# A change to a kernel

A Trainium2 kernel in raw Bass. Each change is traced through the code before it is run; then its result is given, and at the end why.

## The inputs

From the reference program:

~~~python
D_MODEL = 2048
BATCH = 1
SEQ = 256
DEPTH = 1
DEC_BATCH = 8
DEC_SEQ = 4
PAST_LEN = 256
PAGE_SIZE = 128
GDN_HEADS = 8
GDN_DK = 128
GDN_DV = 128
GDN_CONV = 4
GDN_CHUNK = 64
GDN_QK_W = GDN_HEADS * GDN_DK
GDN_V_W = GDN_HEADS * GDN_DV
DSA_HEADS = 8
DSA_KV_HEADS = 2
DSA_HEAD_DIM = 128
IDX_HEADS = 8
IDX_DIM = 64
IDX_SCALE = IDX_HEADS ** -0.5 * IDX_DIM ** -0.5
DSA_TOPK = 256
Q_BLOCK = 128
ROPE_THETA = 500000.0
ROPE_FRACTION = 4
D_FF = 5632
FFN_CONV = 3
NORM_EPS = 1e-6
kernel_name = "hybrid_gdn_dsa_convffn_decode_step"
~~~

The reference program's inputs, by name, type and shape:

~~~text
x_prompt: float32 [1, 256, 2048]
x_sample: float32 [8, 4, 2048]
c_prompt: float32 [1, 2048]
c_sample: float32 [8, 2048]
cache_k: float32 [1, 20, 128, 2, 128]
cache_v: float32 [1, 20, 128, 2, 128]
cache_idx_k: float32 [1, 20, 128, 64]
page_table: int32 [8, 2]
state_gdn: float32 [1, 8, 8, 128, 128]
state_gdn_conv: float32 [1, 8, 3, 3072]
state_ffn_conv: float32 [1, 8, 2, 11264]
w_ada: float32 [1, 2048, 12288]
b_ada: float32 [1, 12288]
g_norm1: float32 [1, 2048]
w_in: float32 [1, 2048, 10328]
w_gdn_conv: float32 [1, 4, 3072]
a_log: float32 [1, 8]
dt_bias: float32 [1, 8]
g_gdn_norm: float32 [1, 128]
w_gdn_out: float32 [1, 1024, 2048]
w_dsa_out: float32 [1, 1024, 2048]
w_o: float32 [1, 2048, 2048]
g_norm2: float32 [1, 2048]
w_up: float32 [1, 2048, 11264]
w_ffn_conv: float32 [1, 3, 11264]
b_ffn_conv: float32 [1, 11264]
w_down: float32 [1, 5632, 2048]
g_final: float32 [2048]
~~~

## The kernel

This version passes the check below. Parts that the changes do not touch are left out, as marked.

~~~python
from contextlib import ExitStack
import numpy as np
import concourse.bass as bass
from concourse import mybir
P = 128
D_MODEL, SEQ, DB, TS = 2048, 256, 8, 4
PAGE, PAST, NPOOL = 128, 256, 20
H, DK, CONV = 8, 128, 4
QH, KV, HD = 8, 2, 128
IH, ID = 8, 64
D_FF, FCONV = 5632, 3
ROPE_THETA, EPS = 500000.0, 1e-6
# ... lines 13 to 27 left out
LC, BL = 5, 32
# ... lines 29 to 166 left out
def constants():
# ... lines 168 to 175 left out
    c["lev"] = lev[:, LC:]
    c["levc"] = np.concatenate([lev[q:q + BL, :LC, q:q + BL] for q in range(0, P, BL)])
    c["idc"] = np.concatenate([np.eye(BL)] * (P // BL)).astype(f)
    c["own"] = np.repeat(np.eye(P // BL), BL, axis=0).astype(f)
# ... lines 180 to 225 left out
CONST_SIZE = {"ident": P, "ones": P, "folds": TB * NCP, "fold1": NCP, "eps": 1, "nhalf": 1, "one": 1, "neg": P, "lev": (LV - LC) * P, "levc": LC * BL, "idc": BL, "own": P // BL, "neg_s": P, "lev_s": 2 * P, "pnm": NS,
# ... lines 227 to 230 left out
def decoder_step(nc, A, O):
# ... lines 232 to 235 left out
    with ctx:
# ... lines 237 to 248 left out
        cv, off = {}, 0
        for name, size in CONST_SIZE.items():
# ... lines 251 to 253 left out
            cv[name] = consts[:, off:off + size]
            off += size
        ident, ones = cv["ident"], cv["ones"]
        lev = cv["lev"].rearrange("p (l i) -> p l i", l=LV - LC)
        levc = cv["levc"].rearrange("p (l i) -> p l i", l=LC)
        back = cv["back"].rearrange("p (r m n) -> p r m n", r=2, m=2)
        lev_s = cv["lev_s"].rearrange("p (l i) -> p l i", l=2)
        rope = cv["rope"].rearrange("p (m n) -> p m n", m=4)
        causal = cv["causal"].rearrange("p (c k) -> p c k", c=2)
        causal_s, sel, eps_c, one_c = cv["causal_s"], cv["sel"], cv["eps"], cv["one"]
# ... lines 264 to 292 left out
        og = Place(qkv_at).take("og", [P, 2 * H, N], f32r)
# ... lines 294 to 359 left out
        sq = np_.take("sq", [P, 2, N])
# ... lines 361 to 367 left out
        bt = gp.take("bt", [P, 2, 4, P])
        btc = Place(gp.at).take("btc", [P, LC, 4, BL])
        tt = gp.take("tt", [P, 8, P])
        dec = Place(gp.at).take("dec", [P, 4, P])
        x_p = gp.take("x_p", [P, 4, P])
        x_c = x_p[:, 0, :].rearrange("p (c n) -> p c n", c=4)
        kend = gp.take("kend", [P, 4, P])
# ... lines 375 to 386 left out
        u_t = gq.take("u_t", [P, 2, P])
# ... lines 388 to 391 left out
        st_p = gq.take("st_p", [P, 2, P])
        st_fin = gq.take("st_fin", [P, 2, P])
        r_1 = gq.take("r_1", [P, 2, P])
        ttc = gq.take("ttc", [P, 8, BL])
        b_c = r_1[:, 0, :].rearrange("p (c n) -> p c n", c=4)
# ... lines 397 to 416 left out
        nv = [nv_0[:, 0, :], nv_0[:, 1, :], nv_1[:, 0, :], nv_1[:, 1, :]]
# ... lines 418 to 425 left out
        ssq = sm.take("ssq", [P, 4])
# ... lines 427 to 440 left out
        fa = Place(qkv_at)
        act_hi = fa.take("act_hi", [P, 4 * FC, N], f32r)
        act_lo = fa.take("act_lo", [P, 4 * FC, N], f32r)
        assert fa.at <= dsa_at
        fp = Place(dsa_at)
        y_g = fp.take("y_g", [P, CT, N])
        y_v = fp.take("y_v", [P, CT, N])
        ftl = fp.take("ftl", [P, 2 * FT, HI_F])
        fpt = fp.take("fpt", [P, 2 * FT, FCONV - 1])
        assert fp.at <= rows_at
        fh = Place(np_.at)
        hcx = fh.take("hcx", [P, 2 * FT, NS])
        htmp = Place(ht_at).take("htmp", [P, 2 * FT, DB])
        for q_ in (pl, gq, tp, fh):
            assert q_.at <= nc.sbuf_usable_end, (q_.at, nc.sbuf_usable_end)
        bank = [ctx.enter_context(nc.psum_tensor(f"bank{i}", [P, 512], f32)) for i in range(8)]
        hs_p = bank[2][:, :].rearrange("p (k n) -> p k n", k=KT)
        def sem(name):
            return ctx.enter_context(nc.semaphore(name))
        raw_in = [sem(f"raw_in{i}") for i in range(RAW)]
        raw_free = [sem(f"raw_free{i}") for i in range(RAW)]
        hi_ready = sem("hi_ready")
        lo_ready = sem("lo_ready")
        ring_free = sem("ring_free")
        cond_cp = sem("cond_cp")
        cond_done = sem("cond_done")
        grp_free = [sem(f"grp_free{i}") for i in range(4)]
        act_in = sem("act_in")
        const_in, out_done = sem("const_in"), sem("out_done")
        x_back = [sem("x_back0"), sem("x_back1")]
        c_ready = sem("c_ready")
        sq_ready, sq_used, ssq_ready, rs_ready = sem("sq_ready"), sem("sq_used"), sem("ssq_ready"), sem("rs_ready")
        xr_ready, sq_sum = sem("xr_ready"), sem("sq_sum")
        h_t, h_hi_ready, h_lo_ready = sem("h_t"), sem("h_hi_ready"), sem("h_lo_ready")
        hs_t, hs_hi, hs_lo = sem("hs_t"), sem("hs_hi"), sem("hs_lo")
        conv_w, conv_y, conv_used = sem("conv_w"), sem("conv_y"), sem("conv_used")
# ... lines 477 to 483 stand in the diff
        g_pe = lambda u, what: len(g_steps) * u + g_steps.index(what) + 1
        q_steps = ["kt", "vt", "x0", "dt0", "x1", "dt1", "kss", "", "", "", "kt2", "u", "oc", "ss"] + 7 * [""] + ["ot"]
        q_pe = lambda s, what, n=0: len(q_steps) * s + q_steps.index(what) + 1 + n
        ada_free, pd_done, mix_part, mix_cast = sem("ada_free"), sem("pd_done"), sem("mix_part"), sem("mix_cast")
        X = {n: sem("dsa_" + n) for n in (
            "load raw rot rotb rotd v l8 iwt iwd sw idx rel acc iqm sidx srel ssc newk ikl kvl vt vtd clr qm "
            "s m p pn pt ptm pts o on ot end").split()}
        g_sig, mix_done = sem("g_sig"), sem("mix_done")
        x_done = sem("x_done")
        tap_done, y_done, sil_done = sem("tap_done"), sem("y_done"), sem("sil_done")
        act_done, act_hi_done, act_ready, down_done = sem("act_done"), sem("act_hi_done"), sem("act_ready"), sem("down_done")
        hist_z = sem("hist_z")
        y_ready, parked, bias_done = sem("y_ready"), sem("parked"), sem("bias_done")
        early_done, early_in = sem("early_done"), [sem(f"early_in{i}") for i in range(RAW_E)]
        E_BANK = (0, 2, 6)
        used = [0] * 4
        gbase = {}
        for name, groups, sets in (("in", N_IN, 2), ("go", KT // CT, 4), ("wo", KT // CT, 3),
                                   ("up0", 16, 2), ("dn0", 8, 2), ("up1", 16, 2), ("dn1", 8, 2), ("up2", 12, 2), ("dn2", 8, 2)):
            gbase[name] = list(used)
            for s_ in range(sets):
                used[(s_ + (name in ("go", "wo"))) % sets] += (groups - s_ + sets - 1) // sets
        def grp(name, sets, g, i=0, per=0):
            if name in ("go", "wo"):
                return (g + 1) % sets, gbase[name][(g + 1) % sets] + g // sets
            return g % sets, gbase[name][g % sets] + g // sets + i * (per // sets)
        stretches, uses = [], [0] * RAW
        for first, end, size in ((0, BASE["in"], RAW), (BASE["in"], BASE["in"] + 4 * N_IN, RAW_I), (BASE["mix"], BASE["mix"] + NFILL, RAW_M), (BASE["go"], NSLOTS, RAW)):
            stretches.append((first, end, size, list(uses)))
            for s_ in range(end - first):
                uses[s_ % size] += 1
        def raw_at(name, j, i=0, per=0):
            if name == "early":
                return j % RAW_E, j // RAW_E
            s_ = BASE[name] + j
            first, _, size, before = next(t for t in stretches if t[0] <= s_ < t[1])
# ... lines 520 to 555 left out
        def turned_tiles(m):
            n = TURNED[m]
            if n == 0:
                return ikk[0:ID, :].unsqueeze(1), 1
# ... lines 560 to 568 left out
        SMALL = slice(ID, ID + P)
# ... lines 570 to 573 left out
        def _(sp):
# ... lines 575 to 601 left out
            def gather_kv(k):
# ... lines 603 to 605 left out
                sp.dma_start(v_c[:, b, g, :],
                              A["cv"][ds(pid, 1), :, :].rearrange("s p n -> (s p) n")).then_inc(X["kvl"], 16)
# ... lines 608 to 618 left out
            for n, (first, end, size, before) in enumerate(stretches):
                if n == 0:
                    for what in FIRST:
# ... lines 622 to 626 left out
                        if what in (("ada1", 2), ("ada1", 4)):
                            k0, done = (0, x_back[0]) if what[1] == 2 else (KT // 2, x_back[1])
                            sp.dma_start(x[:, k0:k0 + KT // 2, :].rearrange("p k n -> p (k n)"),
                                         A["x"][:, k0 * N:(k0 + KT // 2) * N]).then_inc(done, 16)
# ... lines 631 to 693 left out
            sp.wait_ge(G["spout"], 16 * NPAIR)
# ... lines 695 to 697 left out
        def _(pool):
# ... lines 699 to 703 left out
            def lo(name, j, i=0, per=0):
# ... lines 705 to 707 left out
                cols = SMALL if small(name, j) else slice(0, CT * P)
# ... lines 709 to 717 left out
            def root_of_mean(out, sums, done):
# ... lines 719 to 721 left out
                nc.gpsimd.tensor_tensor(out, out, cv["nhalf"].to_broadcast(out.shape), ALU.pow).then_inc(done, 1)
            for p in range(NPOS):
                if pair_at(p) and pair_at(p)[0] and pair_at(p)[1] == 3:
                    pool.wait_ge(G["rs"], pair_at(p)[0])
                    root_of_mean(rsq[:, :], ssq[:, :], G["root"])
                if quad_at(p) and quad_at(p)[1] == 15:
                    pool.wait_ge(Q["rs"], quad_at(p)[0] + 1)
                    root_of_mean(rsq_s[:, :], ssq_s[:, :], Q["root"])
# ... lines 730 to 732 left out
                if p == NPOS - NTAIL + 1:
                    pool.wait_ge(G["rs"], NPAIR)
                    root_of_mean(rsq[:, :], ssq[:, :], G["root"])
# ... lines 736 to 740 left out
        def _(act):
# ... lines 742 to 766 left out
            def squares_of(n, i, s_, tile_done=None, before=0):
# ... lines 768 to 770 left out
                A_(sq[:, s_, :], x[:, ds(i * 2 + s_, 1), :].rearrange("p k n -> p (k n)"),
# ... lines 772 to 791 left out
            def tiles_round():
                for k in range(KT):
                    if k in (0, 4):
                        act.wait_ge(hs_t, 5 + k // 4)
                        ks = slice(0, 4) if k == 0 else slice(4, KT)
# ... lines 797 to 859 left out
            def first_squares(m):
                for t in (0, 4):
                    A_(sqp_2[m][:, t:t + 4, :], qkv[:, 8 * m + t:8 * m + t + 4, 0:SEQ], ACT.Square)
                A_(sqs[:, 8 * m:8 * m + 8, :], qkv[:, 8 * m:8 * m + 8, SEQ:], ACT.Square).then_inc(G["sq"], 1)
            def first_norms():
                act.wait_ge(G["ssq"], 4)
# ... lines 866 to 869 left out
                A_(tb[:, T_C, :], ln_t[:, 1, :], ACT.Exp, scale=-0.5).then_inc(G["ln"], 1)
# ... lines 871 to 957 left out
            for n in range(1, N_IN + 1):
# ... lines 959 to 997 left out
                if n in (4, 5):
                    for s_ in range(4):
                        m = 8 * (n - 4) + 2 * s_
                        relu_unit(m)
                        relu_unit(m + 1)
                        if s_ < 3:
                            hi_in(j + 1 + s_)
                        if s_ == 0 and n - 1 in TURNED:
                            turn_copy(n - 1)
                    continue
                if 0 <= u < UNITS:
                    probs(u)
                hi_in(j + 1)
                if n - 1 in TURNED:
                    turn_copy(n - 1)
                if KV <= u < UNITS:
                    probs_t(u)
                hi_in(j + 2)
                if n == 7:
                    for s_ in range(2):
                        act.wait_ge(X["sidx"], s_ + 1)
                        A_(rel_s[:, s_, :], bank[6 + s_][:, 0:L_S], ACT.Relu).then_inc(X["srel"], 1)
                if n == U_0:
                    act.wait_ge(X["clr"], 1)
                    act.dma_start(ccx[:, :, 0:HI_S], A["gdn_hist"].rearrange("p (t n) -> p t n", t=QKV_T)).then_inc(const_in, 16)
                if N_QKV <= n - 1 < N_IN - 1:
                    silu_tiles(n - 1)
                hi_in(j + 3)
                if n == N_IN - 4:
                    act.wait_ge(G["rq"], 1)
                    state_load(0, 0)
                    state_load(0, 1)
                if n == N_IN - 4:
                    early_gates()
                if n in (N_IN - 4, N_IN - 3):
                    first_squares(n - N_IN + 4)
                if n == N_IN - 1:
# ... lines 1035 to 1041 stand in the diff
                act.sem_inc(G["rs"], 1)
            def pair_store(u):
                act.dma_start(O["state_p"][2 * u:2 * u + 2, :, :].rearrange("h p n -> p h n"), st_fin[:, :, :]).then_inc(G["spout"], 16)
            def pair_round(u):
                act.wait_ge(G["og"], u + 1)
                A_(og[:, 2 * u:2 * u + 2, 0:SEQ], z[:, 2 * u:2 * u + 2, 0:SEQ], ACT.Copy).then_inc(G["oh"], 1)
            def pair_act(u, k):
# ... lines 1049 to 1054 stand in the diff
                    if l == 0:
                        act.wait_ge(G["bt"], 3 * u + 2)
                    if l < LC:
                        A_(x_p[:, 0, :], bank[3][:, 0:4 * BL], ACT.Copy).then_inc(G["xs"], 1)
                    elif l == LC:
                        for q in HALVES:
                            qs = slice(q, q + P // 2)
                            last = A_(x_p[qs, :, qs], bank[3][qs, :].rearrange("p (c n) -> p c n", c=4)[:, :, qs], ACT.Copy)
                        last.then_inc(G["xs"], 1)
                    else:
                        A_(x_p[:, :, :].rearrange("p c n -> p (c n)"), bank[3][:, :], ACT.Copy).then_inc(G["xs"], 1)
                if k in (16, 19):
# ... lines 1067 to 1074 stand in the diff
                    pair_round(u - 1)
            def quad_act(s, k):
                if k == 0:
                    act.wait_ge(Q["e"], s + 1)
                    A_(e_s[:, :], e_s[:, :], ACT.Exp).then_inc(Q["dec"], 1)
                if k == 1 and s:
                    act.wait_ge(sout[1], 32)
                    state_load(s, 1)
                if k in (2, 4):
                    act.wait_ge(Q["pe"], q_pe(s, f"x{k // 2 - 1}"))
                    A_(x_s[:, :], bank[7][:, 2 * P:3 * P], ACT.Copy).then_inc(Q["xs"], 1)
                if k == 11:
                    act.wait_ge(Q["pe"], q_pe(s, "u"))
                    A_(u_s[:, :], bank[7][:, 0:P], ACT.Copy).then_inc(Q["us"], 1)
                if k == 13:
                    act.wait_ge(Q["o"], s + 1)
                    A_(junk[:, :], o_s[:, :], ACT.Square, scale=t_q(T_C, s), accum_out=ssq_s[:, :])
                    act.drain()
                    act.sem_inc(Q["rs"], 1)
                if k == 14 and s == 0:
                    quad_tiles(1)
                if k in (15, 17, 19, 21):
                    state_store(s, (k - 15) // 2)
                if k in (16, 18):
                    act.wait_ge(sout[k // 2 - 8], 16 * (2 * s + 1))
                    state_load(s, 2 + k // 2 - 8)
                if k == 20 and s == 0:
                    act.wait_ge(sout[0], 32)
                    state_load(1, 0)
            def gate_tiles(j):
                what, m, _ = D_GROUPS[D_LAST[j]]
                if what == "ds":
                    return
                wait_fill(act, j)
                to = pd if what == "gd" else sg
                for c in range(CT):
                    last = A_(to[:, CT * m + c, :], bank[c][:, 0:N], ACT.Sigmoid)
                last.then_inc(g_sig, 1)
            quad_tiles(0)
            for p in range(NPOS):
# ... lines 1115 to 1118 left out
                if quad_at(p - 1) and quad_at(p - 1)[1] == QST - 1:
                    s = quad_at(p - 1)[0]
                    act.wait_ge(Q["og"], s + 1)
                    A_(og[:, 4 * s:4 * s + 4, SEQ:], z[:, 4 * s:4 * s + 4, SEQ:], ACT.Copy).then_inc(Q["oh"], 1)
                if p == NPOS - NTAIL:
                    pair_norm(NPAIR - 1)
# ... lines 1125 to 1226 left out
        def _(dve):
# ... lines 1228 to 1235 left out
            def cond_bias(n):
# ... lines 1237 to 1239 left out
                T_(ada[:, k:k + CT, :], bank[4 + q][:, CT * P:CT * P + CT * NCP].rearrange("p (c n) -> p c n", c=CT)[:, :, 0:NC],
                   vec[:, V_BADA + k:V_BADA + k + CT].unsqueeze(2).to_broadcast([P, CT, NC]), ALU.add).then_inc(bias_done, 1)
                if q:
                    dve.drain()
                    STT(amul[:, k - KT:k - KT + CT, :], ada[:, k:k + CT, :], 1.0,
                        vec[:, V_G1 + k - KT:V_G1 + k - KT + CT].unsqueeze(2).to_broadcast([P, CT, NC]), ALU.add, ALU.mult).then_inc(h_t, 1)
# ... lines 1246 to 1251 left out
            def scale_x(q):
                xq = x[:, 4 * q:4 * q + 4, :]
                T_(xq, xq, bank[7][:, 0:N].unsqueeze(1).to_broadcast([P, 4, N]), ALU.mult).then_inc(xr_ready, 1)
# ... lines 1255 to 1260 left out
            of_b = lambda a: a.unsqueeze(2).to_broadcast([P, 4, TS, DB])
            def samples(b):
                k = slice(4 * b, 4 * b + 4)
# ... lines 1264 to 1267 left out
            def lo_samples(b):
                k = slice(4 * b, 4 * b + 4)
# ... lines 1270 to 1308 left out
            of_b16 = lambda a: a.unsqueeze(2).to_broadcast([P, KT, TS, DB])
            def second_scale():
                STT(amul[:, :, :], ada[:, 4 * KT:5 * KT, :], 1.0, vec[:, V_G2:V_G2 + KT].unsqueeze(2).to_broadcast([P, KT, NC]), ALU.add, ALU.mult)
                dve.drain()
            def second_samples(ks, count):
                T_(hs_p[:, ks, :], hs[:, ks, :], bank[7][:, SEQ:N].unsqueeze(1).to_broadcast([P, count, NS]), ALU.mult)
                dve.drain()
                sh = ada[:, 3 * KT + ks.start:3 * KT + ks.stop, 1:NC].unsqueeze(2).to_broadcast([P, count, TS, DB])
# ... lines 1317 to 1324 left out
            def second_norm():
                ka, kb = slice(0, 4), slice(4, KT)
# ... lines 1327 to 1347 left out
            bc4 = lambda a, s: a.to_broadcast(s)
            def cos_part(n):
# ... lines 1350 to 1353 left out
                pr = slice(0, tiles.shape[0])
# ... lines 1355 to 1362 left out
            def sin_part(n):
# ... lines 1364 to 1366 left out
                pr = slice(0, turn_end(m))
# ... lines 1368 to 1374 left out
            def rows_part():
# ... lines 1376 to 1394 left out
                T_(rows[:, 3, SEQ:].rearrange("p (t b) -> p t b", b=DB), rows[:, 0, SEQ:].rearrange("p (t b) -> p t b", b=DB),
                   rows[:, 0, N - DB:N].unsqueeze(1).to_broadcast([H, TS, DB]), ALU.subtract).then_inc(row_dve, 1)
# ... lines 1397 to 1407 left out
            def iqm_half(u):
                pr = slice(ID * u, ID * (u + 1))
# ... lines 1410 to 1424 left out
            def prompt_rounds(r0, r1):
                for r in range(r0, r1):
                    take_eight(r, sets[0:2])
            def sample_rounds(r0, r1):
                for r in range(r0, r1):
# ... lines 1430 to 1463 left out
            def scores_part(u):
                dve.wait_ge(X["s"], u + 1)
                if u < KV:
# ... lines 1467 to 1474 left out
                    T_(pn[:, :].rearrange("p (t b) -> p t b", b=DB), s_s[:, PAST:].unsqueeze(2).to_broadcast([P, TS, DB]),
                       cv["pnm"].rearrange("p (t b) -> p t b", b=DB), ALU.mult)
# ... lines 1477 to 1495 left out
            def out_part(u):
# ... lines 1497 to 1507 left out
                dve.sem_inc(X["on"], 1)
            def keep_part(u):
                dve.wait_ge(X["ot"], u + 1)
# ... lines 1511 to 1524 left out
            def history():
                dve.wait_ge(const_in, 80)
                h0, h1, h2 = (ccx[:, :, m * DB:(m + 1) * DB] for m in range(CONV - 1))
                wq = lambda w_: vec[:, V_WC + w_ * QKV_T:V_WC + (w_ + 1) * QKV_T].unsqueeze(2).to_broadcast([P, QKV_T, DB])
# ... lines 1529 to 1562 left out
            def sample_rows():
                dve.wait_ge(row_act, 2)
                for m in range(4):
                    T_(rows_q[:, m, :, :], rows[:, m, SEQ:].unsqueeze(1).to_broadcast([H, H, NS]),
                       sel[0:H, :].unsqueeze(2).to_broadcast([H, H, NS]), ALU.mult)
# ... lines 1568 to 1570 left out
                dve.sem_inc(G["rq"], 1)
            def head_rows(u):
                for hh in range(2):
                    last = S_(rows_m[:, hh, :], rows[:, 0, 0:SEQ], sel[0:H, 2 * u + hh:2 * u + hh + 1], None, ALU.mult)
                last.then_inc(G["rowm"], 1)
            def first_tables():
                dve.wait_ge(G["tr"], 1)
# ... lines 1578 to 1583 left out
                for s in range(2):
                    S_(fb[:, s, :], cv["bcol"], t_q(T_F, s), None, ALU.mult)
                dve.drain()
            def last_tables():
                dve.wait_ge(G["ln"], 1)
# ... lines 1589 to 1596 left out
            for g in range(2):
                for c in range(DB // 2):
                    T_(lhs8[:, g, :].rearrange("p (c h t b) -> p c h t b", c=DB // 2, h=hg_, b=2)[:, c, :, :, :],
                       sm_iw[:, SEQ:].rearrange("p (t c b) -> p c t b", c=DB // 2, b=2)[:, c, :, :].unsqueeze(1).to_broadcast([H + IH, hg_, TS, 2]),
                       ident[0:H + IH, H + 4 * g:H + 4 * g + 4].unsqueeze(2).unsqueeze(3).to_broadcast([H + IH, hg_, TS, 2]), ALU.mult)
# ... lines 1602 to 1617 left out
            for hg in range(2):
                S_(wsel[:, hg, :].rearrange("p (c h n) -> p c h n", h=hg_, n=DB),
                   cv["tsel"].rearrange("p (c n) -> p c n", n=DB).unsqueeze(2).to_broadcast([P, P // NS, hg_, DB]),
# ... lines 1621 to 1635 left out
            for u in range(2):
                pr = slice(ID * u, ID * (u + 1))
# ... lines 1638 to 1699 left out
            def mix_bias(g):
                t = 2 * KT + CT * TB * g
                qc = lambda a: a.rearrange("p (q c) n -> p q c n", c=CT)
                dve.wait_ge(cond_done, 2 * KT // CT + g + 1)
                T_(qc(ada[:, t:t + CT * TB, :]),
                   bank[7][:, TURN_COL:TURN_COL + CT * TB * NCP].rearrange("p (c q n) -> p q c n", c=CT, q=TB)[:, :, :, 0:NC],
                   qc(vec[:, V_BADA + t:V_BADA + t + CT * TB].unsqueeze(2).to_broadcast([P, CT * TB, NC])), ALU.add).then_inc(ada_free, 1)
            def gated_sparse(j):
                what, m, _ = D_GROUPS[D_LAST[j]]
                if what != "ds":
                    return
                wait_fill(dve, j)
                dve.wait_ge(g_sig, m + 1)
                for c in range(CT):
                    last = T_(pd[:, CT * m + c, :], bank[c][:, 0:N], pd[:, CT * m + c, :], ALU.mult)
                last.then_inc(pd_done, 1)
            def pair_scale(u):
                dve.wait_ge(G["root"], u + 1)
                for ch in range(4):
                    S_(o_t[:, ch, :], o_t[:, ch, :], rsq[:, ch:ch + 1], t_p(T_C, u, ch), ALU.mult, ALU.mult)
                dve.drain()
                dve.sem_inc(G["on"], 1)
            def pair_gate(u):
                dve.wait_ge(G["ot"], u + 1)
                for hh in range(2):
                    h = 2 * u + hh
                    last = STT(z[:, h, 0:SEQ], bank[5][:, hh * SEQ:(hh + 1) * SEQ], vec[:, V_GN:V_GN + 1], z[:, h, 0:SEQ], ALU.mult, ALU.mult)
                last.then_inc(G["og"], 1)
            def pair_lo(u):
                dve.wait_ge(G["oh"], u + 1)
                T_(og[:, H + 2 * u:H + 2 * u + 2, 0:SEQ], z[:, 2 * u:2 * u + 2, 0:SEQ],
                   og[:, 2 * u:2 * u + 2, 0:SEQ].bitcast(f32), ALU.subtract).then_inc(G["ol"], 1)
            ch4 = lambda a: a.rearrange("p (c n) -> p c n", c=4)
            def level_mask(l):
                T_(bt[:, l % 2, :, :], ch4(bank[6][:, :]), lev[:, l - LC, :].unsqueeze(1).to_broadcast([P, 4, P]), ALU.mult).then_inc(G["bt"], 1)
            def small_masks():
                for q in range(0, P, BL):
                    CP(b_c[q:q + BL, :, :], ch4(bank[6][q:q + BL, :])[:, :, q:q + BL])
                dve.drain()
# ... lines 1739 to 1746 stand in the diff
                    for ch in range(4):
                        last = STT(dec[:, ch, :], bank[3][:, ch * P:(ch + 1) * P], t_p(T_GC, u, ch), cv["neg"], ALU.subtract, ALU.min)
                    last.then_inc(G["e"], 1)
                    dve.wait_ge(G["pe"], g_pe(u, "kt"))
                    for ch in range(4):
                        last = S_(kend[:, ch, :], bank[4][:, ch * P:(ch + 1) * P], t_p(T_F, u, ch), None, ALU.mult)
                    last.then_inc(G["kend"], 1)
                    d0 = tb[:, T_D, 0:2 * H].rearrange("p (c h) -> p h c", c=2)[:, 2 * u:2 * u + 2, :]
                    for m in range(2):
                        last = T_(ttc[:, 4 * m:4 * m + 4, :].rearrange("p (h c) n -> p h c n", h=2),
                                  cv["idc"].unsqueeze(1).unsqueeze(1).to_broadcast([P, 2, 2, BL]),
                                  d0.unsqueeze(3).to_broadcast([P, 2, 2, BL]), ALU.mult)
                    last.then_inc(G["t"], 1)
                    dve.wait_ge(G["dec"], u + 1)
                    T_(bank[6][:, :], bank[6][:, :], dec[:, :, :].rearrange("p c n -> p (c n)"), ALU.mult)
                    dve.drain()
                    small_masks()
                if k == 1:
                    dve.wait_ge(G["pe"], g_pe(u, "vt"))
                    for ch in range(4):
                        last = S_(nv[ch], bank[4][:, ch * P:(ch + 1) * P], t_p(T_N, u, ch), None, ALU.mult)
                    last.then_inc(G["nv"], 1)
                    T_(qkd[:, :, :].rearrange("p c n -> p (c n)"), bank[5][:, :], dec[:, :, :].rearrange("p c n -> p (c n)"), ALU.mult)
                    level_mask(LC)
                if k == 4:
                    level_mask(LC + 1)
                if k in range(3, 3 + 2 * LV, 2):
                    l = (k - 3) // 2
                    dve.wait_ge(G["pe"], g_pe(u, f"dt{l}"))
                    for q in HALVES if l == LC else ():
                        qs = slice(q, q + P // 2)
                        for m in range(2):
                            tv = tt[qs, 4 * m:4 * m + 4, qs]
                            last = T_(tv, tv, ch4(bank[4 + m][qs, :])[:, :, qs], ALU.subtract)
                    for m in range(0 if l == LC else 2 if l < LC else 1):
                        t_m, w_ = (ttc, 4 * BL) if l < LC else (tt, 4 * P)
                        tv = t_m[:, 4 * m:4 * m + 4, :].rearrange("p c n -> p (c n)")
                        last = T_(tv, tv, bank[4 + m][:, 0:w_], ALU.subtract)
                    if l == LC - 1:
# ... lines 1786 to 1791 left out
                if k == 17:
                    dve.wait_ge(G["pe"], g_pe(u, "s1"))
                    CP(st_p[:, :, :].rearrange("p h n -> p (h n)"), bank[3][:, 0:2 * P]).then_inc(G["s1c"], 1)
                    for hh in range(2):
                        CP(o_t[:, 2 * hh, :], bank[4][:, 2 * hh * P:(2 * hh + 1) * P])
                if k == 18:
                    dve.wait_ge(G["pe"], g_pe(u, "ks"))
                    for hh in range(2):
                        last = STT(r_1[:, hh, :], bank[5][:, hh * P:(hh + 1) * P], t_p(T_NE, u, 2 * hh + 1), nv[2 * hh + 1],
                                   ALU.mult, ALU.add)
                    last.then_inc(G["r1"], 1)
                    for hh in range(2):
                        S_(o_t[:, 2 * hh + 1, :], bank[5][:, (2 + hh) * P:(3 + hh) * P], t_p(T_E, u, 2 * hh + 1), None, ALU.mult)
                if k == 20:
                    dve.wait_ge(G["pe"], g_pe(u, "s2"))
                    dve.drain()
                    if u:
                        dve.wait_ge(G["spout"], 16 * u)
                    for hh in range(2):
                        h = 2 * u + hh
                        STT(st_fin[:, hh, :], st_p[:, hh, :], eend[:, H * DB + H + h:H * DB + H + h + 1],
# ... lines 1813 to 1821 left out
            def quad_dve(s, k):
                col = lambda m: bank[7][:, m * P:(m + 1) * P]
                if k == 0:
                    dve.wait_ge(Q["pe"], q_pe(s, "kt"))
                    STT(e_s[:, :], col(0), t_q(T_GC, s), cv["neg_s"], ALU.subtract, ALU.min).then_inc(Q["e"], 1)
# ... lines 1827 to 1829 left out
                    T_(kmask[:, :, :], col(3).unsqueeze(1).to_broadcast([P, DB, P]), fb[:, s, :].unsqueeze(2).to_broadcast([P, DB, P]), ALU.mult)
                    dve.wait_ge(Q["dec"], s + 1)
# ... lines 1832 to 1834 left out
                    T_(bt_s[:, :, :], col(1).unsqueeze(1).to_broadcast([P, 2, P]), lev_s, ALU.mult).then_inc(Q["bt"], 1)
                if k == 1:
                    dve.wait_ge(Q["pe"], q_pe(s, "vt"))
                    S_(nv_s[:, :], col(0), t_q(T_N, s), None, ALU.mult).then_inc(Q["nv"], 1)
# ... lines 1839 to 1855 left out
                if k == 17:
                    dve.wait_ge(Q["root"], s + 1)
                    S_(o_s[:, :], o_s[:, :], rsq_s[:, :], t_q(T_C, s), ALU.mult, ALU.mult).then_inc(Q["on"], 1)
# ... lines 1859 to 1868 left out
                if k == 21:
                    dve.wait_ge(Q["pe"], q_pe(s, "ot"))
                    zs = z[:, 4 * s:4 * s + 4, SEQ:]
                    STT(zs, col(0).rearrange("p (h n) -> p h n", h=4), vec[:, V_GN:V_GN + 1], zs, ALU.mult, ALU.mult).then_inc(Q["og"], 1)
            dve.wait_ge(out_done, 16 * 5)
            for p in range(NPOS):
# ... lines 1875 to 1878 left out
                if quad_at(p - 1) and quad_at(p - 1)[1] == QST - 1:
                    s = quad_at(p - 1)[0]
                    dve.wait_ge(Q["oh"], s + 1)
                    T_(og[:, H + 4 * s:H + 4 * s + 4, SEQ:], z[:, 4 * s:4 * s + 4, SEQ:],
                       og[:, 4 * s:4 * s + 4, SEQ:].bitcast(f32), ALU.subtract).then_inc(Q["ol"], 1)
# ... lines 1884 to 1895 left out
            dve.wait_ge(G["spout"], 16 * NPAIR)
# ... lines 1897 to 1916 left out
            def residual(bs, t, gate_tile):
# ... lines 1918 to 1921 left out
                for c in range(CT):
                    gt, ps = row(ada[:, ds(gate_tile + (t + c), 1), :]), bank[2 * bs + c][:, SEQ:N]
                    T_(tb(ps), tb(ps), gt[:, 1:NC].unsqueeze(1).to_broadcast([P, TS, DB]), ALU.mult)
# ... lines 1925 to 1929 left out
            def gather_squares(n, g):
                dve.wait_ge(sq_ready, 4 + (n - 1) * KT + 2 * g + 2)
                if g == 0:
                    CP(sq_acc[:, :, :], sq[:, :, :]).then_inc(sq_sum, 1)
                else:
                    dve.wait_ge(sq_sum, 4 + (n - 1) * (KT // CT - 1) + g)
                    T_(sq_acc[:, :, :], sq_acc[:, :, :], sq[:, :, :], ALU.add).then_inc(sq_sum, 1)
# ... lines 1937 to 1940 left out
            wf = lambda w_: vec[:, V_WF + w_ * 2 * FT:V_WF + (w_ + 1) * 2 * FT].unsqueeze(2).to_broadcast([P, 2 * FT, DB])
# ... lines 1942 to 2019 left out
        def _(pe):
            MM = nc.tensor.matmul
            row = lambda a: a.rearrange("p k n -> p (k n)")
            def tr(out, in_, n):
# ... lines 2024 to 2055 left out
            def late_turn():
                pe.wait_ge(cond_cp, 2 * KT // CT + NA // AS + 5)
                for c in range(CT):
                    last = MM(bank[7][:, TURN_COL + c * TB * NCP:TURN_COL + (c + 1) * TB * NCP], cond_t[:, c * P:(c + 1) * P],
                              cv["folds"], start=True, stop=True)
                last.then_inc(cond_done, 1)
            def turn(n):
                pe.wait_ge(cond_cp, n + 3)
                for c in range(CT):
                    last = MM(bank[4 + n % 2][:, CT * P + c * NCP:CT * P + (c + 1) * NCP], cond_2[n % 2][:, c * P:(c + 1) * P],
                              cv["fold1"], start=True, stop=True)
# ... lines 2067 to 2115 left out
            def norm_part(n, s_):
                pe.wait_ge(sq_ready, 4 + (n - 1) * KT + s_ + 1)
                MM(bank[7][:, 0:N], ones, sq[:, s_ % 2, :], start=False, stop=(s_ == KT - 1)).then_inc(sq_used, 1)
# ... lines 2119 to 2155 left out
            def weights_t():
                pe.wait_ge(parked, N_EARLY)
                pe.wait_ge(X["l8"], 1)
                for c in range(2):
                    tr(bank[6][:, c * (H + IH):(c + 1) * (H + IH)], sm_iw[:, c * P:(c + 1) * P], H + IH)
# ... lines 2161 to 2164 left out
            def values_t():
                pe.wait_ge(X["v"], 1)
                pe.wait_ge(X["rotd"], 4)
                for c in range(2):
                    for m in range(KV):
                        tr(bank[4][:, (c * KV + m) * P:(c * KV + m + 1) * P], dsa[:, QH + KV + m, c * P:(c + 1) * P], P)
                for m in range(KV):
                    ins = tr(bank[5][0:NS, m * P:(m + 1) * P], dsa[:, QH + KV + m, SEQ:], P)
                ins.then_inc(X["vt"], 1)
            def index_unit(m):
# ... lines 2175 to 2180 left out
                pr = slice(ID * (h_ % 2), ID * (h_ % 2) + ID)
# ... lines 2182 to 2213 left out
            def unit_turn(u):
                pe.wait_ge(X["p"], u + 1)
                if u < KV:
                    pe.wait_ge(X["pn"], u + 1)
                    for g in range(2):
                        tr(bank[5][:, g * P:(g + 1) * P], s_s[:, g * P:(g + 1) * P], P)
                    ins = tr(bank[5][0:NS, 2 * P:3 * P], pn[:, :], P)
                else:
                    for c in range(3):
                        ins = tr(bank[5][:, c * P:(c + 1) * P], s_p[:, c * P:(c + 1) * P], P)
                ins.then_inc(X["pt"], 1)
            def unit_values(u):
                if u < KV:
                    pe.wait_ge(X["ptm"], u + 1)
                    pe.wait_ge(X["vtd"], 1)
                    rows_c = lambda c: slice(NS * c, NS * (c + 1))
# ... lines 2230 to 2245 left out
            def unit_back(u):
                pe.wait_ge(X["on"], u + 1)
# ... lines 2248 to 2253 left out
                else:
                    for c in range(2):
                        ins = tr(bank[7][:, c * P:(c + 1) * P], o_n[:, c, :], P)
                ins.then_inc(X["ot"], 1)
            def token_rows():
                pe.wait_ge(row_act, 2)
                pe.wait_ge(G["rq"], 1)
                pe.wait_ge(X["end"], UNITS)
                for m in range(4):
                    for c in range(2):
                        tr(bank[6][:, m * NT + c * H:m * NT + (c + 1) * H], rows[:, m, c * P:(c + 1) * P], H)
# ... lines 2265 to 2268 left out
                MM(bank[6][:, P + H * DB:P + H * DB + 2 * H], ones[0:H, :], em[:, :, :].rearrange("p c h -> p (c h)"),
                   start=True, stop=True).then_inc(G["tr"], 1)
            def token_sums(part):
                m, t = 1 - part // 2, H * (part // 2)
                pe.wait_ge(G["sq"], part // 2 + 1)
# ... lines 2274 to 2281 left out
                ins.then_inc(G["ssq"], 1)
# ... lines 2283 to 2325 left out
            def quad_read(s, k):
                return {0: (Q["bt"], s + 1), 1: (Q["nv"], s + 1), 2: (Q["xs"], 2 * s + 1), 3: (Q["t"], 3 * s + 2), 4: (Q["xs"], 2 * s + 2),
                        5: (Q["t"], 3 * s + 3), **{6 + q: (Q["ksc"], 4 * s + q + 1) for q in range(4)}, 10: (Q["r"], s + 1), 11: (Q["us"], s + 1), 12: (Q["o"], s + 1),
                        21: (Q["og"], s + 1)}.get(k, (Q["up"], 8 * s + k - 12) if k > 12 else (Q["t"], 3 * s + 3))
            def fill_turn(g, done):
                pe.wait_ge(cond_cp, 2 * KT // CT + g + 4)
                pe.wait_ge(*(quad_read(*done) if done else (G["ln"], 1)))
                if g:
                    pe.wait_ge(ada_free, g)
                for c in range(CT):
                    last = MM(bank[7][:, TURN_COL + c * TB * NCP:TURN_COL + (c + 1) * TB * NCP], cond_t[:, c * P:(c + 1) * P],
                              cv["folds"], start=True, stop=True)
                last.then_inc(cond_done, 1)
            dh, dl = (lambda k: do_r[:, k, :]), (lambda k: do_r[:, LO_TILE[k], :])
            def fill(j, done):
# ... lines 2341 to 2357 left out
                if j in TURN_AT:
                    fill_turn(TURN_AT[j], done)
            blk = lambda n, ch: bank[n][:, ch * P:(ch + 1) * P]
            sub = lambda n, q, ch: bank[n][q:q + BL, ch * BL:(ch + 1) * BL]
            def pair_back(u):
                pe.wait_ge(G["on"], u + 1)
                for ch in range(4):
                    ins = tr(blk(5, ch), o_t[:, ch, :], P)
                ins.then_inc(G["ot"], 1)
            def pair_pe(u, k):
                part = lambda t, ch: qkv[:, t + 2 * u + ch // 2, (ch % 2) * P:(ch % 2 + 1) * P]
                if k == 0:
                    pe.wait_ge(G["rowm"], u + 1)
                    if u:
                        pe.wait_ge(G["o"], u)
                    else:
                        bs, cnt = grp("in", 2, N_IN - 2)
                        pe.wait_ge(grp_free[bs], cnt + 2)
                    for h_ in range(2):
                        ins = MM(bank[3][:, h_ * SEQ:(h_ + 1) * SEQ], ones[0:H, :], rows_m[:, h_, :], start=True, stop=True)
                    ins.then_inc(G["pe"], 1)
                    for ch in range(4):
                        MM(blk(6, ch), part(H, ch), part(H, ch), start=True, stop=True)
                        MM(blk(5, ch), part(H, ch), part(0, ch), start=True, stop=True)
                    for ch in range(4):
                        ins = tr(blk(4, ch), part(H, ch), P)
                    ins.then_inc(G["pe"], 1)
                if k == 1:
                    pe.wait_ge(G["kend"], u + 1)
                    for ch in range(4):
                        ins = tr(blk(4, ch), part(2 * H, ch), P)
                    ins.then_inc(G["pe"], 1)
                if k in range(2, 2 + 2 * LV, 2):
                    l = (k - 2) // 2
                    pe.wait_ge(G["t"], (LV + 1) * u + l + 1)
                    pe.wait_ge(G["bt"], 3 * u + max(1, l - LC + 2))
                    for ch in range(4):
                        if l < LC:
                            for q in range(0, P, BL):
                                ins = MM(sub(3, q, ch), btc[q:q + BL, l, ch, :], ttc[q:q + BL, 4 + ch, :], start=True, stop=True)
                        elif l == LC:
                            for q in HALVES:
                                qs = slice(q, q + P // 2)
                                ins = MM(blk(3, ch)[qs, qs], bt[qs, l % 2, ch, qs], tt[qs, 4 + ch, qs], start=True, stop=True)
                        else:
                            ins = MM(blk(3, ch), bt[:, l % 2, ch, :], tt[:, 4 + ch, :], start=True, stop=True)
                    ins.then_inc(G["pe"], 1)
                if k in range(3, 3 + 2 * LV, 2):
                    l = (k - 3) // 2
# ... lines 2407 to 2412 stand in the diff
                                MM(sub(4, q, ch), x_c[q:q + BL, ch, :], ttc[q:q + BL, ch, :], start=True, stop=True)
                        for ch in range(4):
                            for q in range(0, P, BL):
                                ins = MM(sub(5, q, ch), ttc[q:q + BL, ch, :], x_c[q:q + BL, ch, :], start=True, stop=True)
                    elif l == LC:
                        for ch in range(4):
                            for q in HALVES:
                                qs = slice(q, q + P // 2)
                                MM(blk(4, ch)[qs, qs], x_p[qs, ch, qs], tt[qs, ch, qs], start=True, stop=True)
                        for ch in range(4):
                            for q in HALVES:
                                qs = slice(q, q + P // 2)
                                ins = MM(blk(5, ch)[qs, qs], tt[qs, ch, qs], x_p[qs, ch, qs], start=True, stop=True)
                    else:
                        for ch in range(4):
                            ins = MM(blk(4, ch), x_p[:, ch, :], tt[:, ch, :], start=True, stop=True)
                    ins.then_inc(G["pe"], 1)
                if u and k == 15:
                    pair_back(u - 1)
                if k == 16:
                    pe.wait_ge(G["t"], (LV + 1) * (u + 1))
                    pe.wait_ge(G["nv"], u + 1)
                    for h_ in range(2):
                        ins = MM(blk(6, h_), tt[:, 2 * h_, :], nv[2 * h_], start=True, stop=True)
                    ins.then_inc(G["pe"], 1)
                if k == 17:
                    pe.wait_ge(G["us"], 2 * u + 1)
                    for h_ in range(2):
                        MM(blk(3, h_), kend[:, 2 * h_, :], u_t[:, h_, :], start=True, stop=True)
                    for h_ in range(2):
                        ins = MM(blk(4, 2 * h_), qkd[:, 2 * h_, :], u_t[:, h_, :], start=True, stop=True)
                    ins.then_inc(G["pe"], 1)
                if k == 18:
                    pe.wait_ge(G["s1c"], u + 1)
                    if u:
                        pe.wait_ge(G["og"], u)
                    for h_ in range(2):
                        MM(blk(5, h_), part(H, 2 * h_ + 1), st_p[:, h_, :], start=True, stop=True)
                    for h_ in range(2):
                        ins = MM(blk(5, 2 + h_), part(0, 2 * h_ + 1), st_p[:, h_, :], start=True, stop=True)
                    ins.then_inc(G["pe"], 1)
                if k == 19:
                    pe.wait_ge(G["r1"], u + 1)
                    for h_ in range(2):
                        ins = MM(blk(6, 2 + h_), tt[:, 2 * h_ + 1, :], r_1[:, h_, :], start=True, stop=True)
                    ins.then_inc(G["pe"], 1)
                if k == 20:
                    pe.wait_ge(G["us"], 2 * u + 2)
                    for h_ in range(2):
                        MM(blk(3, 2 + h_), kend[:, 2 * h_ + 1, :], u_t[:, h_, :], start=True, stop=True)
                        ins = MM(blk(4, 2 * h_ + 1), qkd[:, 2 * h_ + 1, :], u_t[:, h_, :], start=True, stop=True)
                    ins.then_inc(G["pe"], 1)
            def quad_pe(s, k):
                if k == 0:
                    pe.wait_ge(Q["kqv"], s + 1)
                    pe.wait_ge(G["rowm"], 1)
                    if s:
                        pe.wait_ge(Q["og"], s)
                    else:
                        pe.wait_ge(G["ln"], 1)
# ... lines 2473 to 2476 left out
                    tr(blk(7, 3), kv_s[:, 0, :], P).then_inc(Q["pe"], 1)
                if k == 1:
                    pe.wait_ge(Q["bt"], s + 1)
                    tr(blk(7, 0), kv_s[:, 1, :], P).then_inc(Q["pe"], 1)
                if k in (2, 4):
                    l = k // 2 - 1
                    pe.wait_ge(Q["t"], 3 * s + l + 1)
                    pe.wait_ge(Q["nv"], s + 1)
                    MM(blk(7, 2), bt_s[:, l, :], tt_s[:, 1, :], start=True, stop=True).then_inc(Q["pe"], 1)
                if k == 3:
                    pe.wait_ge(Q["xs"], 2 * s + 1)
                    MM(blk(7, 0), x_s[:, :], tt_s[:, 0, :], start=True, stop=True)
                    MM(blk(7, 1), tt_s[:, 0, :], x_s[:, :], start=True, stop=True).then_inc(Q["pe"], 1)
                if k == 5:
                    pe.wait_ge(Q["xs"], 2 * s + 2)
# ... lines 2492 to 2514 left out
                if k == 12:
                    pe.wait_ge(Q["us"], s + 1)
                    MM(blk(7, 1), qkd_s[:, :], u_s[:, :], start=True, stop=True).then_inc(Q["pe"], 1)
                if 13 <= k < 21:
# ... lines 2519 to 2523 left out
                    pr = slice(NS * (m // 2), NS * (m // 2 + 1))
# ... lines 2525 to 2527 left out
                if k == 21:
                    pe.wait_ge(Q["up"], 8 * s + 8)
                    pe.wait_ge(Q["on"], s + 1)
                    tr(blk(7, 0), o_s[:, :], P).then_inc(Q["pe"], 1)
            done, turned = None, 0
            for p in range(NPOS):
                if pair_at(p):
                    pair_pe(*pair_at(p))
                if quad_at(p):
                    if turned:
                        pe.wait_ge(ada_free, turned)
                    done = quad_at(p)
                    quad_pe(*done)
                if p == NPOS - NTAIL + 3:
                    pair_back(NPAIR - 1)
                for j in GAPS[p]:
                    fill(j, done)
                    turned += j in TURN_AT
            pe.wait_ge(G["ol"], NPAIR)
            pe.wait_ge(Q["ol"], 2)
            oh, ol = (lambda k: og[:, k, :]), (lambda k: og[:, H + k, :])
            for m in range(KT // CT):
# ... lines 2550 to 2553 left out
                group("go", 4, m, 2 * m, 2, oh, ol)
# ... lines 2555 to 2609 left out
def kernel(**inputs):
    import concourse.bacc as bacc
    from concourse.bass_utils import run_bass_kernel_spmd
    I = {k: np.asarray(v) for k, v in inputs.items()}
    w_in = I["w_in"][0]
    cuts = np.cumsum([QKV_T * P, Z_T * P, H, H, QH * HD, KV * HD, KV * HD, IH * ID, ID, IH, D_MODEL, D_MODEL])
    qkv_w, z_w, a_w, b_w, dq_w, dk_w, dv_w, iq_w, ik_w, iw_w, gg_w, gd_w = np.split(w_in, cuts[:-1], axis=1)
# ... lines 2617 to 2640 left out
    A = {
# ... lines 2642 to 2654 left out
        "cv": I["cache_v"][0].reshape(NPOOL, PAGE, KV * HD),
# ... lines 2656 to 2673 left out
    def split(a):
        return a[:SEQ], a[SEQ:].reshape(TS, DB, -1).transpose(1, 0, 2)
# ... lines 2676 to 2678 left out
    yp, ys = split(tokens(o["y"], KT))
    kp, ks = split(tokens(o["k"], KV))
    vp, vs = split(tokens(o["v"], KV))
    ip, isa = split(tokens(o["ik"], 1))
# ... lines 2683 to 2692 left out
~~~

## The check

Each version is built for the chip and then run in the instruction-level simulator with its race detector on. The run must end, and the outputs must be finite and agree with the reference within bounds. A version can fail by a data race, a semaphore race, a deadlock, NaN or inf, wrong values, a read of memory that it has not written, or a refusal by the build. The simulator fills memory that was never written with NaN and refuses most reads of bytes that still belong to an earlier tile. The race detector takes semaphore waits and drains, with what follows from them, as order. Queue order serves between TensorE's matmuls and transposes, except in the row-tile case below; on another engine it does not order a compute instruction's write after an earlier compute instruction's read, whatever the distance. It also counts as data races, when nothing orders them, two engines on one PSUM bank and 32-partition quadrant, reads included; two matmuls from different row tiles of one tiling mode into one bank and quadrant; and two Pool instructions in which different Q7 cores both read or both write the same 16 partitions, the cores being counted from each operand's start partition. A wait on an engine's compute instruction covers its earlier compute instructions. Most reads of SBUF or PSUM bytes last written under another tensor's name are refused, padding included.

## Change 1, to the kernel above

~~~diff
--- before.py
+++ after.py
@@ -477,7 +477,7 @@
         small_done = sem("small_done")
         row_dve, row_act = sem("row_dve"), sem("row_act")
         G = {n: sem("gdn_" + n) for n in (
-            "pe rq tr sq ssq ln rowm e dec kend nv t bt xs us s1c r1 o rs root on ot og oh ol spout").split()}
+            "pe rq tr sq ssq ln rowm e dec kend nv t bt xs us s1c r1 o rs root on ot og oh ol spout w").split()}
         Q = {n: sem("quad_" + n) for n in "pe kqv e dec nv t bt xs ksc r us o rs root on up og oh ol".split()}
         sin, sout = [sem("quad_sin0"), sem("quad_sin1")], [sem("quad_sout0"), sem("quad_sout1")]
         g_steps = ["bc", "kt", "vt"] + [f"{n}{l}" for l in range(LV) for n in ("x", "dt")] + ["u0", "s1", "ks", "u1", "s2"]
@@ -1035,7 +1035,7 @@
                     first_norms()
             def pair_norm(u):
                 act.wait_ge(G["o"], u + 1)
-                unused = [r_1[:, 0, :], r_1[:, 1, :], st_p[:, 0, :], st_p[:, 1, :]]
+                unused = [u_t[:, 0, :], u_t[:, 1, :], st_p[:, 0, :], st_p[:, 1, :]]
                 for ch in range(4):
                     A_(unused[ch], o_t[:, ch, :], ACT.Square, scale=t_p(T_C, u, ch), accum_out=ssq[:, ch:ch + 1])
                 act.drain()
@@ -1049,6 +1049,8 @@
                 if k == 0:
                     act.wait_ge(G["e"], u + 1)
                     A_(dec[:, :, :], dec[:, :, :], ACT.Exp).then_inc(G["dec"], 1)
+                if u and k == 2:
+                    pair_norm(u - 1)
                 if k in range(2, 2 + 2 * LV, 2):
                     l = (k - 2) // 2
                     act.wait_ge(G["pe"], g_pe(u, f"x{l}"))
@@ -1067,8 +1069,6 @@
                     m = (k - 16) // 3
                     act.wait_ge(G["pe"], g_pe(u, f"u{m}"))
                     A_(u_t[:, :, :].rearrange("p h n -> p (h n)"), bank[6][:, 2 * m * P:2 * (m + 1) * P], ACT.Copy).then_inc(G["us"], 1)
-                if u and k == 2:
-                    pair_norm(u - 1)
                 if u and k == 3:
                     pair_store(u - 1)
                 if u and k == 17:
@@ -1739,8 +1739,10 @@
                 T_(btc[:, :, :, :], b_c[:, :, :].unsqueeze(1).to_broadcast([P, LC, 4, BL]),
                    levc.unsqueeze(2).to_broadcast([P, LC, 4, BL]), ALU.mult).then_inc(G["bt"], 1)
             def widen():
-                T_(tt[:, :, :].rearrange("p m (q n) -> p m q n", q=P // BL), ttc[:, :, :].unsqueeze(2).to_broadcast([P, 8, P // BL, BL]),
-                   cv["own"].unsqueeze(1).unsqueeze(3).to_broadcast([P, 8, P // BL, BL]), ALU.mult).then_inc(G["t"], 1)
+                for m, done in ((1, G["t"]), (0, G["w"])):
+                    ms = slice(4 * m, 4 * m + 4)
+                    T_(tt[:, ms, :].rearrange("p m (q n) -> p m q n", q=P // BL), ttc[:, ms, :].unsqueeze(2).to_broadcast([P, 4, P // BL, BL]),
+                       cv["own"].unsqueeze(1).unsqueeze(3).to_broadcast([P, 4, P // BL, BL]), ALU.mult).then_inc(done, 1)
             def pair_dve(u, k):
                 if k == 0:
                     dve.wait_ge(G["pe"], g_pe(u, "bc"))
@@ -2407,6 +2409,8 @@
                     pe.wait_ge(G["xs"], LV * u + l + 1)
                     if l == 0:
                         pe.wait_ge(G["bt"], 3 * u + 2)
+                    if l == LC:
+                        pe.wait_ge(G["w"], u + 1)
                     if l < LC:
                         for ch in range(4):
                             for q in range(0, P, BL):
~~~

### Trace

1. The hunks in order.
 - Names: `G` gains `w`, a semaphore `gdn_w`.
 - `pair_norm`: the discarded square outputs of chunks 0 and 1 go to `u_t[:, 0/1, :]` instead of `r_1`.
 - `pair_act` k=2: `pair_norm(u - 1)` moves ahead of the `x0` copy.
 - The old call is removed.
 - `widen`: one multiply over `tt[:, 0:8]` becomes two, first `tt[:, 4:8]` signalling `t`, then `tt[:, 0:4]` signalling `w`.
 - `pair_pe` dt step: at l == LC, TensorE waits `G["w"] >= u + 1`.

2. Semaphore `w`. VectorE alone increments it, once per pair. TensorE alone waits in the printed code, at 1, 2, and so on up to NPAIR. No other increment can meet it. The hardware has 256 semaphores; `G` goes from 26 to 27, `X` has 35 and `Q` 20. `RAW` is not printed, so the total cannot be formed, but growth is one.

3. Count of `t`. The waits need LV+1 per pair. The k range and `k == 16` for u0 give LV=7, so 8 per pair. `ttc` initialisation gives one, and levels 0 to 6 give one each, with `widen` standing for level LC-1=4. The new `widen` still increments `t` once, on its first multiply. The 8(u+1) wait at k=16 is unchanged.

4. Can the x5 matmul at k=12 see a half-built `tt`? It waits `t >= 8u+6`: initialisation plus levels 0–3 gives 5, and the first half of `widen` gives the sixth. It reads `tt[qs, 4 + ch, qs]`, tiles 4–7, exactly what that multiply wrote. The second multiply is then writing tiles 0–3, disjoint bytes.

5. The dt5 matmuls at k=13 read `tt[qs, ch, qs]`, tiles 0–3, as both moving and stationary operand. They follow `pe.wait_ge(G["w"], u + 1)`, which sits before the `l < LC` branch and so before every dt5 matmul. For u=0 the value is 1, for u=1 it is 2, for the last pair NPAIR. This closes the read.

6. Does VectorE's subtraction at k=13 read its own second-half output without order? It waits for `dt5`; TensorE issued that after the `w` wait, so both halves have completed. The Trainium skill's Vector page names a semaphore as one cure for a stale same-engine read after write, and this chain supplies one.

7. `btc` shares bytes with `tt`: LC·4·BL = 640 floats, covering tiles 0–4. TensorE last reads `btc` at x4 (k=10). VectorE reaches `widen` at k=11 after the `dt4` wait, which covers x4. Each half rewrites its tiles whole, the zeros from `own` included, so no byte is later read under the `btc` name. Whether a drain separates the `ttc` subtraction from `widen` is in the omitted lines 1786–1791; the new second read of `ttc` follows the same point as the first.

8. Shapes: `ttc[:, ms, :]` is [P,4,32], broadcast to [P,4,4,32]; `own` gives [P,1,4,1], broadcast likewise; output is [P,4,4,32]. The operand rank is as before. The next write of `ttc` comes after the next pair's `bc`, behind dt5 and so behind `w`.

9. Is `u_t` still being read when `pair_norm(u - 1)` overwrites it? Its last readers are s2 at k=20 of pair u-1. VectorE does `dve.wait_ge(G["pe"], g_pe(u, "s2"))` before signalling `o`, and `pair_norm` waits `G["o"]` for that pair. Covered. The `us` copy at k=16 of pair u writes `u_t` again, after `act.drain()`. Nobody reads the discarded squares.

10. Why the earlier position matters for `r_1`: `b_c` lives in `r_1[:, 0, :]`, written by VectorE at k=0 of pair u. The former writer stood behind the `bt >= 3u+2` wait; the moved call does not. With `u_t` as target that conflict is absent, and `r_1` has no ScalarE write here.

11. The other `pair_norm` operands: `st_p` was read by TensorE at k=18 and VectorE at k=20, both for pair u-1. The `o` increment lies in the omitted lines, so its exact place behind the `st_p` read is not seen; the ScalarE write behind it only moved before one copy. The `ssq` reuse follows `pair_round(u - 2)` at k=17 of pair u-1, behind the `og` chain from `root`.

12. Can the moved wait lock up? TensorE itself waits `G["o"] >= u` at k=0 of pair u, so x0 needs that signal already. VectorE sends it during pair u-1 without needing ScalarE's k=2 of pair u. The `x0` copy keeps its `bt` wait, which protects `dec` under `x_p`. The tail call waits `o >= NPAIR` and then writes `u_t` after its last reader.

13. Weighing: no fault was found. The riskiest new access is dt5's read of `tt` tiles 0–3, closed by `pe.wait_ge(G["w"], u + 1)`; next is the `u_t` overwrite, closed by the wait on `G["o"]`. The forecast is a pass, with the omitted lines around `widen` and `G["o"]` as residual doubt.

Verdict before the run: it passes the check (chance of passing: 91 in 100).

### Result

The version passed the check. It also gave the right result on a Trainium2 chip.

## Why change 1 passed

A near version failed with a data race:

~~~text
RaceCondition: Single-core race (core 0)
WRITE(r_1_147) without proper synchronization with prior op WRITE(r_1_147) which is DVE instruction #632, but this WRITE is only synchronized with DVE instructions through #624.
Prior Instruction I-6721 : DVE TensorCopy out=[dt.float32@r_1_147_set:[[256, 32], [1, 128]]] in=[dt.float32@bank6_set:[[512, 32], [128, 4], [1, 32]]] 
Current Instruction I-3477 : ACT Activation wait:S[gdn_o]>=1 out=[dt.float32@r_1_147_set:[[256, 128], [1, 128]], dt.float32@ssq_173_set:[[4, 128], [1, 1]]] in=[dt.float32@o_t_142_set:[[512, 128], [1, 128]], 0, dt.float32@tb_167_set+90:[[144, 128], [1, 1]], 0] func=ActivationFunctionType.Square 
~~~

From that version to this one:

~~~diff
--- before.py
+++ after.py
@@ -1036,5 +1036,5 @@
             def pair_norm(u):
                 act.wait_ge(G["o"], u + 1)
-                unused = [r_1[:, 0, :], r_1[:, 1, :], st_p[:, 0, :], st_p[:, 1, :]]
+                unused = [u_t[:, 0, :], u_t[:, 1, :], st_p[:, 0, :], st_p[:, 1, :]]
                 for ch in range(4):
                     A_(unused[ch], o_t[:, ch, :], ACT.Square, scale=t_p(T_C, u, ch), accum_out=ssq[:, ch:ch + 1])
~~~

The place most easily broken is `pair_norm(u - 1)`, now called ahead of the `x0` copy. At k=0 of pair u VectorE's `small_masks` does `CP(b_c[q:q + BL, :, :], ...)`, and `b_c` is `r_1[:, 0, :]`. In the kernel before the change the ScalarE squares into `r_1` came after the `x0` branch, whose `act.wait_ge(G["bt"], 3 * u + 2)` covers those copies. The moved call is ahead of that wait: its own `act.wait_ge(G["o"], u + 1)` is a signal from the earlier pair, and the `act.wait_ge(G["e"], u + 1)` at k=0 covers only VectorE instructions before those copies.

The near version kept `r_1` as target. Its message names just that pair: a DVE TensorCopy from bank6 into 32 partitions of r_1 (#632), and an ACT Square waiting `gdn_o>=1`, which reaches DVE only through #624.

The line that keeps this version right is `unused = [u_t[:, 0, :], u_t[:, 1, :], ...]`. VectorE does not write `u_t` in the printed code; its TensorE readers at k=17 and k=20 precede VectorE's wait for `s2`, and the s2 wait comes before pair u-1's `o` signal, likely, since that increment is left out. The split `widen` holds through `pe.wait_ge(G["w"], u + 1)` before dt5. The deciding rule, that a write needs semaphore order after another engine's write, comes from the message and the check.

The trace in hindsight. The forecast was right. Step 10 decided it, with step 9: it names the `b_c` alias, the lost `bt` cover and `u_t` as the way out, which the near run confirms. Step 13 ranked dt5's read first and the `u_t` overwrite second; both are closed.

Recounted: LV=7 gives 8 `t` increments per pair; x5 waits 8u+6; 640 floats span tiles 0–4; `G` goes from 26 to 27 names, `X` 35, `Q` 19. Step 2 is false on one count: it gives `Q` 20 names where the printed string has 19. Nothing in the forecast rests on it.

Steps 7, 9 and 11 rested on left-out lines: the drain before `widen` and the place of the `o` increment. The pass settles both for the simulator; the version's right result on the chip is one run.

To carry over. When a call that writes discarded results is moved ahead of a wait, list the aliases of its target buffers and check that the waits still in front cover each other engine's latest access to those bytes.
